# Ordering of the shared scratch tile in the mixer's output projection on the Vector engine

A Trainium2 kernel in raw Bass, reviewed for correctness before it was run.

## The reference

~~~python
import math
import jax, jax.numpy as jnp
from jax import lax
import numpy as np
D_MODEL = 1024
BATCH = 1
SEQ = 256
DEPTH = 2
HEAD_DIM = 64
CHUNK = 64
Q_BLOCK = 128
N_HEADS_A = 8
N_HEADS_B = 8
N_HEADS_C = 8
N_HEADS_D = 8
N_KV_D = 2
LEFT_CHUNKS_C = 8
REL_CLIP = 128
WINDOW_D = 128
WINDOW_CHUNKS_D = WINDOW_D // CHUNK
D_FF = 2816
D_PLE = 256
EPS = 1e-6
NEG = -1e30
A_W = N_HEADS_A * HEAD_DIM
B_W = N_HEADS_B * HEAD_DIM
C_W = N_HEADS_C * HEAD_DIM
D_W = N_HEADS_D * HEAD_DIM
KV_W = N_KV_D * HEAD_DIM
MIX_EVEN = A_W + B_W
MIX_ODD = C_W + D_W
IN_EVEN = 3 * A_W + N_HEADS_A + 3 * B_W
IN_ODD = 3 * C_W + D_W + 2 * KV_W
kernel_name = 'hybrid_streaming_fox_sb_chunk_swa'
def rmsnorm(x, g):
    xf = x.astype(jnp.float32)
    y = xf * lax.rsqrt(jnp.mean(xf * xf, axis=-1, keepdims=True) + EPS)
    return (y * g.astype(jnp.float32)).astype(x.dtype)
def swiglu(x, w_gu, w_down):
    g, u = jnp.split(x @ w_gu, 2, axis=-1)
    return (jax.nn.silu(g) * u) @ w_down
def split_cols(t, sizes):
    return jnp.split(t, [int(c) for c in np.cumsum(sizes)[:-1]], axis=-1)
def heads(t, n):
    b, s, _ = t.shape
    return t.reshape(b, s, n, HEAD_DIM).transpose(0, 2, 1, 3)
def unheads(t):
    b, n, s, hd = t.shape
    return t.transpose(0, 2, 1, 3).reshape(b, s, n * hd)
def forgetting_attention(q, k, v, f_logit, b_f):
    b, h, s, hd = q.shape
    nb = s // Q_BLOCK
    log_f = jax.nn.log_sigmoid(f_logit.astype(jnp.float32) + b_f.astype(jnp.float32))
    F = jnp.cumsum(log_f, axis=1).transpose(0, 2, 1)
    qb = q.reshape(b, h, nb, Q_BLOCK, hd).transpose(2, 0, 1, 3, 4)
    Fq = F.reshape(b, h, nb, Q_BLOCK).transpose(2, 0, 1, 3)
    kpos = jnp.arange(s)
    scale = HEAD_DIM ** -0.5
    def block(args):
        qi, Fi, bi = args
        qpos = bi * Q_BLOCK + jnp.arange(Q_BLOCK)
        logits = (jnp.einsum('bhqd,bhkd->bhqk', qi, k).astype(jnp.float32) * scale
                  + Fi[..., None] - F[:, :, None, :])
        logits = jnp.where(kpos[None, :] <= qpos[:, None], logits, NEG)
        w = jax.nn.softmax(logits, axis=-1)
        return jnp.einsum('bhqk,bhkd->bhqd', w.astype(v.dtype), v)
    out = lax.map(block, (qb, Fq, jnp.arange(nb)))
    return out.transpose(1, 2, 0, 3, 4).reshape(b, h, s, hd)
def stick_breaking_attention(q, k, v):
    b, h, s, hd = q.shape
    nb = s // Q_BLOCK
    qb = q.reshape(b, h, nb, Q_BLOCK, hd).transpose(2, 0, 1, 3, 4)
    kpos = jnp.arange(s)
    scale = HEAD_DIM ** -0.5
    def block(args):
        qi, bi = args
        qpos = bi * Q_BLOCK + jnp.arange(Q_BLOCK)
        z = jnp.einsum('bhqd,bhkd->bhqk', qi, k).astype(jnp.float32) * scale
        strict = kpos[None, :] < qpos[:, None]
        log_1m = jnp.where(strict, jax.nn.log_sigmoid(-z), 0.0)
        incl = lax.cumsum(log_1m, axis=3, reverse=True)
        excl = jnp.concatenate([incl[..., 1:], jnp.zeros_like(incl[..., :1])], axis=-1)
        a = jnp.where(strict, jnp.exp(jax.nn.log_sigmoid(z) + excl), 0.0)
        return jnp.einsum('bhqk,bhkd->bhqd', a.astype(v.dtype), v)
    out = lax.map(block, (qb, jnp.arange(nb)))
    return out.transpose(1, 2, 0, 3, 4).reshape(b, h, s, hd)
def chunk_band(t, n_left):
    b, h, s, hd = t.shape
    nc = s // CHUNK
    tp = jnp.pad(t.reshape(b, h, nc, CHUNK, hd), ((0, 0), (0, 0), (n_left, 0), (0, 0), (0, 0)))
    band = jnp.stack([tp[:, :, o:o + nc] for o in range(n_left + 1)], axis=3)
    return band.reshape(b, h, nc, (n_left + 1) * CHUNK, hd)
def band_geometry(nc, n_left):
    band = (n_left + 1) * CHUNK
    m = jnp.arange(band)
    rel = n_left * CHUNK + jnp.arange(CHUNK)[:, None] - m[None, :]
    valid = ((jnp.arange(nc)[:, None] - n_left) * CHUNK + m[None, :]) >= 0
    return rel, valid
def chunked_relbias_attention(q, k, v, rel_table):
    b, h, s, hd = q.shape
    nc = s // CHUNK
    qc = q.reshape(b, h, nc, CHUNK, hd)
    kb = chunk_band(k, LEFT_CHUNKS_C)
    vb = chunk_band(v, LEFT_CHUNKS_C)
    rel, valid = band_geometry(nc, LEFT_CHUNKS_C)
    bias = rel_table.astype(jnp.float32)[:, jnp.clip(rel, -REL_CLIP, REL_CLIP) + REL_CLIP]
    logits = (jnp.einsum('bhcqd,bhckd->bhcqk', qc, kb).astype(jnp.float32) * HEAD_DIM ** -0.5
              + bias[:, None])
    logits = jnp.where(valid[:, None, :], logits, NEG)
    w = jax.nn.softmax(logits, axis=-1)
    return jnp.einsum('bhcqk,bhckd->bhcqd', w.astype(v.dtype), vb).reshape(b, h, s, hd)
def sliding_window_gqa(q, k, v, sink):
    b, hq, s, hd = q.shape
    hkv = k.shape[1]
    g = hq // hkv
    nc = s // CHUNK
    qc = q.reshape(b, hkv, g, nc, CHUNK, hd)
    kb = chunk_band(k, WINDOW_CHUNKS_D - 1)
    vb = chunk_band(v, WINDOW_CHUNKS_D - 1)
    rel, valid = band_geometry(nc, WINDOW_CHUNKS_D - 1)
    slopes = jnp.exp2(-8.0 * jnp.arange(1, hq + 1, dtype=jnp.float32) / hq)
    alibi = (-slopes[:, None, None] * jnp.abs(rel).astype(jnp.float32)).reshape(hkv, g, 1, CHUNK, -1)
    logits = (jnp.einsum('bkgcqd,bkcmd->bkgcqm', qc, kb).astype(jnp.float32) * HEAD_DIM ** -0.5
              + alibi)
    logits = jnp.where(valid[:, None, :], logits, NEG)
    sink_l = jnp.broadcast_to(sink.astype(jnp.float32).reshape(hkv, g, 1, 1, 1), logits.shape[:-1] + (1,))
    w = jax.nn.softmax(jnp.concatenate([logits, sink_l], axis=-1), axis=-1)[..., :-1]
    return jnp.einsum('bkgcqm,bkcmd->bkgcqd', w.astype(v.dtype), vb).reshape(b, hq, s, hd)
def even_mixer(h, w_in, b_f, w_out):
    qa, ka, va, fa, qb, kb, vb = split_cols(h @ w_in, [A_W, A_W, A_W, N_HEADS_A, B_W, B_W, B_W])
    oa = forgetting_attention(heads(qa, N_HEADS_A), heads(ka, N_HEADS_A), heads(va, N_HEADS_A), fa, b_f)
    ob = stick_breaking_attention(heads(qb, N_HEADS_B), heads(kb, N_HEADS_B), heads(vb, N_HEADS_B))
    return jnp.concatenate([unheads(oa), unheads(ob)], axis=-1) @ w_out
def odd_mixer(h, w_in, rel_table, sink, w_out):
    qc, kc, vc, qd, kd, vd = split_cols(h @ w_in, [C_W, C_W, C_W, D_W, KV_W, KV_W])
    oc = chunked_relbias_attention(heads(qc, N_HEADS_C), heads(kc, N_HEADS_C), heads(vc, N_HEADS_C), rel_table)
    od = sliding_window_gqa(heads(qd, N_HEADS_D), heads(kd, N_KV_D), heads(vd, N_KV_D), sink)
    return jnp.concatenate([unheads(oc), unheads(od)], axis=-1) @ w_out
def setup_inputs(seed: int = 0) -> dict:
    key = jax.random.key(seed)
    ks = jax.random.split(key, 24)
    f32 = jnp.float32
    ne = (DEPTH + 1) // 2
    no = DEPTH // 2
    def w(k, shape, fan_in):
        return jax.random.normal(k, shape, f32) * fan_in ** -0.5
    def gain(k, shape):
        return 1.0 + 0.01 * jax.random.normal(k, shape, f32)
    return {
        'x': jax.random.normal(ks[0], (BATCH, SEQ, D_MODEL), f32),
        'p': jax.random.normal(ks[1], (DEPTH, BATCH, SEQ, D_PLE), f32),
        'ln_ffn1': gain(ks[2], (DEPTH, D_MODEL)),
        'w_ffn1_gu': w(ks[3], (DEPTH, D_MODEL, 2 * D_FF), D_MODEL),
        'w_ffn1_down': w(ks[4], (DEPTH, D_FF, D_MODEL), D_FF),
        'ln_mix': gain(ks[5], (DEPTH, D_MODEL)),
        'w_in_even': w(ks[6], (ne, D_MODEL, IN_EVEN), D_MODEL),
        'b_forget': 1.0 + 5.0 * jax.random.uniform(ks[7], (ne, N_HEADS_A), f32),
        'w_out_even': w(ks[8], (ne, MIX_EVEN, D_MODEL), MIX_EVEN),
        'w_in_odd': w(ks[9], (no, D_MODEL, IN_ODD), D_MODEL),
        'rel_bias': 0.1 * jax.random.normal(ks[10], (no, N_HEADS_C, 2 * REL_CLIP + 1), f32),
        'sinks': 0.5 * jax.random.normal(ks[11], (no, N_HEADS_D), f32),
        'w_out_odd': w(ks[12], (no, MIX_ODD, D_MODEL), MIX_ODD),
        'ln_ffn2': gain(ks[13], (DEPTH, D_MODEL)),
        'w_ffn2_gu': w(ks[14], (DEPTH, D_MODEL, 2 * D_FF), D_MODEL),
        'w_ffn2_down': w(ks[15], (DEPTH, D_FF, D_MODEL), D_FF),
        'ln_ple': gain(ks[16], (DEPTH, D_MODEL)),
        'w_ple_gate': w(ks[17], (DEPTH, D_MODEL, D_MODEL), D_MODEL),
        'w_ple_proj': w(ks[18], (DEPTH, D_PLE, D_MODEL), D_PLE),
        'ln_final': gain(ks[19], (D_MODEL,)),
    }
def reference(x, p, ln_ffn1, w_ffn1_gu, w_ffn1_down, ln_mix, w_in_even, b_forget, w_out_even,
              w_in_odd, rel_bias, sinks, w_out_odd, ln_ffn2, w_ffn2_gu, w_ffn2_down,
              ln_ple, w_ple_gate, w_ple_proj, ln_final):
    for i in range(DEPTH):
        j = i // 2
        x = x + 0.5 * swiglu(rmsnorm(x, ln_ffn1[i]), w_ffn1_gu[i], w_ffn1_down[i])
        h = rmsnorm(x, ln_mix[i])
        if i % 2 == 0:
            x = x + even_mixer(h, w_in_even[j], b_forget[j], w_out_even[j])
        else:
            x = x + odd_mixer(h, w_in_odd[j], rel_bias[j], sinks[j], w_out_odd[j])
        x = x + 0.5 * swiglu(rmsnorm(x, ln_ffn2[i]), w_ffn2_gu[i], w_ffn2_down[i])
        gate = jax.nn.sigmoid(rmsnorm(x, ln_ple[i]) @ w_ple_gate[i])
        x = x + gate * (p[i] @ w_ple_proj[i])
    return rmsnorm(x, ln_final)
_drawn_inputs = setup_inputs
def setup_inputs(seed=0):
    import zlib
    import numpy as np
    out = dict(_drawn_inputs(seed))
    spreads = {}
    factors = {'ln_ffn1': 8.0,
     'ln_mix': 8.0,
     'rel_bias': 31.774,
     'sinks': 7.806,
     'ln_ffn2': 8.0,
     'ln_ple': 64.0,
     'ln_final': 32.215}
    for name, (base, spread) in spreads.items():
        noise = np.random.default_rng([zlib.crc32(name.encode()), seed]).standard_normal(out[name].shape)
        drawn = base * np.exp(spread * noise) if base else spread * noise
        out[name] = __import__('jax').numpy.asarray(drawn.astype(out[name].dtype))
    for name, factor in factors.items():
        out[name] = (out[name] * factor).astype(out[name].dtype)
    return out
~~~

## The kernel before

This version failed with a data race:

~~~text
RaceCondition: Single-core race (core 0)
WRITE(tile_s) without proper synchronization with prior op READ(tile_s) which is DVE instruction #399, but this WRITE is only synchronized with DVE instructions through #398.
Prior Instruction I-3469 : DVE TensorTensor wait:S[tile_half]>=12 out=[dt.float32@xT_set+768:[[2048, 128], [1, 256]]] in=[dt.float32@ps_set+768:[[4096, 128], [1, 256]], dt.float32@tile_s_set:[[256, 128], [1, 256]]] op=AluOpType.add  update:S[half_resid]++1
Current Instruction I-3473 : DVE TensorTensor wait:S[tile_done]>=89 out=[dt.float32@tile_s_set:[[256, 128], [1, 256]]] in=[dt.float32@ps_set+1024:[[4096, 128], [1, 256]], dt.float32@xT_set+1024:[[2048, 128], [1, 256]]] op=AluOpType.add  update:S[tile_half]++1
~~~

Parts that the change does not touch are left out, as marked.

~~~python
from contextlib import ExitStack
import concourse.bass as bass
from concourse import mybir
ALU = mybir.AluOpType
ACT = mybir.ActivationFunctionType
AX_X = mybir.AxisListType.X
F32 = mybir.dt.float32
F32R = mybir.dt.float32r
BF16 = mybir.dt.bfloat16
I32 = mybir.dt.int32
P = 128
D_MODEL, SEQ, D_FF, D_PLE, DEPTH = 1024, 256, 2816, 256, 2
HD = 64
HEADS = 8
GROUP_W = HEADS * HD
CHUNK = 64
REL_CLIP = 128
KD = D_MODEL // P
KF = D_FF // P
KPLE = D_PLE // P
TOK = SEQ // P
EPS = 1e-6
BIG = 1e30
RING = 4
CH = KD * 256
CH_DOWN = (KF // 2) * P
LOGITS = 3 * P
MAGIC = 0x5F3759DF
NO_SIGN = 0x7FFFFFFF
SCALE = HD ** -0.5
# ... lines 31 to 71 left out
PLE_TILES = [("p", m) for m in range(KD)] + [("g", m) for m in range(KD)]
# ... lines 73 to 96 left out
def trunk(nc, x, p, ln_ffn1, w_ffn1_gu, w_ffn1_down, ln_mix, w_in_even, b_forget, w_out_even, w_in_odd,
# ... lines 98 to 108 left out
    rel_scratch = nc.dram_tensor("rel_scratch", [HEADS, 3 * P], F32)
    with ExitStack() as ctx:
        def sb(name, shape, dt):
            return ctx.enter_context(nc.sbuf_tensor(name, shape, dt))
        def sem(name):
            return ctx.enter_context(nc.semaphore(name))
# ... lines 115 to 118 left out
        with ExitStack() as region:
            osp = region.enter_context(nc.sbuf_tensor("osp", [P, KD, 2, SEQ], F32R))
            qT = region.enter_context(nc.sbuf_tensor("qT", [P, 8, SEQ], F32))
            kT = region.enter_context(nc.sbuf_tensor("kT", [P, 8, SEQ], F32))
            vN = region.enter_context(nc.sbuf_tensor("vN", [P, TOK, 2 * GROUP_W], F32))
        with ExitStack() as region:
            hankel = region.enter_context(nc.sbuf_tensor("hankel", [P, HEADS, 257], F32))
        with ExitStack() as region:
            xin = region.enter_context(nc.sbuf_tensor("xin", [P, TOK, D_MODEL], F32))
            gin = region.enter_context(nc.sbuf_tensor("gin", [P, P], F32))
            proj = region.enter_context(nc.sbuf_tensor("proj", [P, KD, SEQ], F32))
            yT = region.enter_context(nc.sbuf_tensor("yT", [P, KD, SEQ], F32))
            yN = region.enter_context(nc.sbuf_tensor("yN", [P, TOK, D_MODEL], F32))
            rel_sb = region.enter_context(nc.sbuf_tensor("rel_sb", [HEADS, 3 * P], F32))
        hff = sb("hff", [P, KF, 2, SEQ], F32R)
        with ExitStack() as region:
            xsB = region.enter_context(nc.sbuf_tensor("xsB", [P, KD, 2, SEQ], F32R))
        with ExitStack() as region:
            pin = region.enter_context(nc.sbuf_tensor("pin", [P, TOK, D_PLE], F32))
            region.enter_context(nc.sbuf_tensor("pin_pad", [P, 6 * 2 * SEQ - TOK * D_PLE], F32))
            psp = region.enter_context(nc.sbuf_tensor("psp", [P, KPLE, 2, SEQ], F32R))
# ... lines 140 to 178 left out
        ps = ctx.enter_context(nc.psum_tensor("ps", [P, 8, 512], F32))
        BANK_S, BANK_PT, BANK_F = 4, 6, 7
        BANK_O = (3, 7)
        BANK_COL, BANK_ROW = 7, 6
# ... lines 183 to 192 left out
        gu_silu, gu_prod, gu_hi, gu_lo = sem("gu_silu"), sem("gu_prod"), sem("gu_hi"), sem("gu_lo")
        resid, xs_hi, xs_lo = sem("resid"), sem("xs_hi"), sem("xs_lo")
        sq_ready, sq_added = sem("sq_ready"), sem("sq_added")
        col_done, row_done = sem("col_done"), sem("row_done")
# ... lines 197 to 199 left out
        wf_hi, wf_lo, fl_done, f_step, f_act = sem("wf_hi"), sem("wf_lo"), sem("fl_done"), sem("f_step"), sem("f_act")
        half_resid, tile_half = sem("half_resid"), sem("tile_half")
        fcum_done, fk_done, bias_ready = sem("fcum_done"), sem("fk_done"), sem("bias_ready")
        chunk_bias = sem("chunk_bias")
# ... lines 204 to 213 left out
        N_CONSTS, N_IDENT = 21, 2
        GU_START = 2
# ... lines 216 to 238 left out
        IN_TILES = [in_tiles(layer) for layer in range(DEPTH)]
        FIRST_SLOT = (12, 8)
        SLOTS = 2 * HEADS + 3
        PLE_UNITS = {"p": (0, 1, 0, 1, 0, 1, 0, 0), "g": (1, 1, 1, 1, 1, 1, 1, 0)}
# ... lines 243 to 250 left out
        def out_slots(layer, m):
            i = len(IN_TILES[layer]) - FIRST_SLOT[layer] + m
            return (i,) if i < SLOTS else ()
        def out_bank(layer, u):
            return (len(IN_TILES[layer]) - 8 + u) % 3
        def is_v(what):
# ... lines 257 to 326 left out
        def _(pool):
# ... lines 328 to 364 left out
            def squares(norm):
                for m in range(KD):
                    R = KD * norm + m
# ... lines 368 to 399 left out
        def _(act):
# ... lines 401 to 452 left out
            def new_stream(norm, m):
                R = KD * norm + m
                act.wait_ge(resid, R + 1)
                if norm < 8:
                    act.activation(stream(norm)[:, m, 0, :], xT[:, m], ACT.Copy, scale=gain(norm, m)).then_inc(xs_hi, 1)
# ... lines 458 to 604 left out
        def _(dve):
# ... lines 606 to 620 left out
                dve.wait_ge(tile_done, T)
                dve.wait_ge(gu_cross, F + 1)
                dve.tensor_tensor(cross[:], ps[:, b:b + 3:2, 0:SEQ], cross[:], ALU.add).then_inc(gu_sum, 1)
                dve.wait_ge(gu_sum, F + 1 + GU_START)
                dve.tensor_tensor(gate_n[:], cross[:], rstd[:].unsqueeze(1).broadcast_to([P, 2, SEQ]),
                                  ALU.mult).then_inc(gu_norm, 1)
                units[0]()
                dve.wait_ge(gu_silu, F + 1)
                dve.wait_ge(gu_norm, F + 1)
                dve.tensor_tensor(hidden[:], silu[:], gate_n[:, 1], ALU.mult).then_inc(gu_prod, 1)
                units[1]()
                dve.wait_ge(gu_prod, F + 1)
                dve.wait_ge(gu_hi, F + 1)
                dve.tensor_tensor(hff[:, f, 1, :], hidden[:], hff[:, f, 0, :].bitcast(F32), ALU.subtract).then_inc(gu_lo, 1)
            def gate_up(ph):
                F0, T0 = ph.F0, state["T"]
                advance(2 * (ph.c0 + RING))
                def straight(f):
                    def unit():
                        split_unit(ptr[0], phase_of(ptr[0]))
                        ptr[0] += 1
                    hidden_step(F0 + f, T0 + 4 * (f // 2) + f % 2 + 3, gu_bank(f), f, (unit, unit))
                for f in range(2):
                    straight(f)
                laps = (ph.chunks - 6) // RING
                with dve.Fori(0, laps) as i:
                    for j in range(RING):
                        f = 2 + j
                        units = tuple((lambda q=ptr[0] + 2 * j + h: split_unit(q, ph, lap=i)) for h in range(2))
                        hidden_step(F0 + f + RING * i, T0 + 4 * (f // 2) + f % 2 + 3 + 2 * RING * i, gu_bank(f),
                                    RING * i + f, units)
                ptr[0] += 2 * RING * laps
                for f in range(2 + RING * laps, KF):
                    straight(f)
                state["T"] += 2 * KF
            def next_tile():
                state["T"] += 1
                dve.wait_ge(tile_done, state["T"])
            def low_part(norm, m):
                R = KD * norm + m
                if norm == 8:
                    return
                dve.wait_ge(xs_hi, R + 1)
                xs = stream(norm)
                dve.wait_ge(resid, R + 1)
                dve.scalar_tensor_tensor(xs[:, m, 1, :], xT[:, m], gain(norm, m), xs[:, m, 0, :].bitcast(F32),
                                         ALU.mult, ALU.subtract).then_inc(xs_lo, 1)
            def inverse_root(norm):
                def step(ins):
                    state["n"] += 1
                    ins.then_inc(nstep, 1)
                    dve.wait_ge(nstep, state["n"])
                dve.wait_ge(col_done, norm + 1)
                step(dve.tensor_scalar(var[:], ps[:, BANK_COL, 0:TOK], 1.0 / D_MODEL, EPS, ALU.mult, ALU.add))
                step(dve.tensor_scalar(rcol[:].bitcast(I32), var[:].bitcast(I32), 1, None, ALU.logical_shift_right))
                step(dve.tensor_scalar(rcol[:].bitcast(I32), rcol[:].bitcast(I32), -1.0, float(MAGIC), ALU.mult, ALU.add))
                step(dve.tensor_scalar(nhalf[:], var[:], -0.5, None, ALU.mult))
                for _ in range(2):
                    step(dve.tensor_tensor(rtmp[:], rcol[:], rcol[:], ALU.mult))
                    step(dve.tensor_tensor(rtmp[:], rtmp[:], nhalf[:], ALU.mult))
                    step(dve.scalar_tensor_tensor(rcol[:], rtmp[:], 1.5, rcol[:], ALU.add, ALU.mult))
                step(dve.tensor_tensor(rtmp[:], rcol[:], rcol[:], ALU.mult))
                step(dve.tensor_tensor(rtmp[:], rtmp[:], nhalf[:], ALU.mult))
                last = dve.scalar_tensor_tensor(rcol[:], rtmp[:], 1.5, rcol[:], ALU.add, ALU.mult)
                last.then_inc(rcol_ready, 1)
                dve.wait_ge(rcol_ready, norm + 1)
                if norm == 8:
                    return
                for t in range(TOK):
                    dve.tensor_scalar(rdiag[:, t], ident[:], rcol[:, t:t + 1], None, ALU.mult).then_inc(rdiag_ready, 1)
                dve.wait_ge(row_done, norm + 1)
                dve.tensor_scalar(rstd[:], ps[:, BANK_ROW, 0:SEQ], -1.0, None, ALU.mult).then_inc(rstd_ready, 1)
                dve.wait_ge(rstd_ready, norm + 1)
            dve.memset(rtmp[:], 0.0).then_inc(gu_sum, GU_START)
            dve.wait_ge(gains_t, 1)
            dve.tensor_copy(gains[:], ps[:, 6, 0:(4 * DEPTH + 1) * KD]).then_inc(gains_ready, 1)
            dve.wait_ge(gains_ready, 1)
            for m in range(KD):
                dve.wait_ge(tile_done, m + 1)
                dve.tensor_copy(xT[:, m], ps[:, m % 4, 0:SEQ]).then_inc(resid, 1)
                if m:
                    low_part(0, m - 1)
                if m in (2, 5):
                    advance(ptr[0] + 1)
            low_part(0, KD - 1)
            advance(4)
            state["T"] = KD
            dve.wait_ge(consts, N_CONSTS)
            dve.tensor_scalar(dist_swa[:].bitcast(I32), dist_swa[:].bitcast(I32), NO_SIGN, None, ALU.bitwise_and).then_inc(dist_abs, 1)
            dve.wait_ge(in_small, 48)
            dve.tensor_scalar(nsink[:], nsink[:], -1.0, None, ALU.mult).then_inc(f_step, 1)
            dve.wait_ge(wf_hi, 1)
            dve.tensor_tensor(wf[:, 1], wf_raw[:], wf[:, 0].bitcast(F32), ALU.subtract).then_inc(wf_lo, 1)
            dve.wait_ge(in_rel, 16)
            dve.tensor_copy(rel_sb[:, 257:], rel_sb[:, 256:257].broadcast_to([HEADS, 3 * P - 257])).then_inc(rel_ext, 1)
            def down(ph, norm):
                for m in range(KD):
                    next_tile()
                    dve.scalar_tensor_tensor(tile_s[:], ps[:, m % 2, 0:SEQ], 0.5, xT[:, m], ALU.mult, ALU.add).then_inc(tile_half, 1)
                    state["h"] += 1
                    dve.wait_ge(tile_half, state["h"])
                    dve.scalar_tensor_tensor(xT[:, m], ps[:, m % 2, SEQ:], 0.5, tile_s[:], ALU.mult, ALU.add).then_inc(resid, 1)
                    if m < KD - 1:
                        advance(ptr[0] + 1)
                    low_part(norm, m)
                    if m < KD - 1:
                        advance(2 * (ph.c0 + 2 * m + 6))
            def forget_gate():
                fp = ps[:, BANK_F, 0:TOK * 2 * HEADS].rearrange("p (t s h) -> p t s h", t=TOK, s=2)
                dve.wait_ge(fl_done, 1)
                for t in range(TOK):
                    last = dve.scalar_tensor_tensor(fl[:, t], fp[:, t, 0], rcol[:, t:t + 1], bf[:], ALU.mult, ALU.add)
                last.then_inc(f_biased, 1)
                dve.wait_ge(f_biased, 1)
                for t in range(TOK):
                    last = dve.scalar_tensor_tensor(fl[:, t], fp[:, t, 1], rcol[:, t:t + 1], fl[:, t], ALU.mult, ALU.add)
                last.then_inc(f_biased, 1)
                dve.wait_ge(f_biased, 2)
                dve.tensor_scalar(fa[:].bitcast(I32), fl[:].bitcast(I32), NO_SIGN, None, ALU.bitwise_and).then_inc(f_step, 1)
                dve.wait_ge(f_act, 2)
                dve.scalar_tensor_tensor(logf[:], fl[:], 0.0, fa[:], ALU.min, ALU.subtract).then_inc(f_step, 1)
            def mixer_in(ph, norm):
                for n, (chunk, col, what, idx, scale) in enumerate(IN_TILES[ph.layer]):
                    if n == 0:
                        inverse_root(norm)
                    bank = in_bank(n)
                    next_tile()
                    if not is_v(what):
                        dst = (qT if what == "q" else kT)[:, idx, :]
                        dve.scalar_tensor_tensor(dst, ps[:, bank, 0:SEQ], scale, rstd[:], ALU.mult, ALU.mult).then_inc(qk_ready, 1)
                    if not slots(ph.layer, n):
                        advance(in_units(ph, n))
                    if ph.layer == 0 and n == 0:
                        forget_gate()
                    if ph.layer == 0 and n == 3:
                        dve.wait_ge(fcum_done, 1)
                        dve.tensor_copy(fcum[:], ps[:, BANK_F, 0:TOK * HEADS].rearrange("p (t h) -> p t h", t=TOK)).then_inc(f_step, 1)
                        dve.wait_ge(f_step, 4)
                    if ph.layer == 0 and 4 <= n < 4 + HEADS:
                        h = n - 4
                        dve.wait_ge(fk_done, h + 1)
                        fk = ps[:, BANK_S + h % 2, 0:SEQ]
                        dve.scalar_tensor_tensor(bias[:, h, 0:P], fk[:, 0:P], fcum[:, 0, h:h + 1], mask_causal[:, 0:P],
                                                 ALU.subtract, ALU.add)
                        dve.scalar_tensor_tensor(bias[:, h, P:], fk, fcum[:, 1, h:h + 1], mask_causal[:, P:],
                                                 ALU.subtract, ALU.add).then_inc(bias_ready, 1)
                    for i in slots(ph.layer, n):
                        attention_step(ph.layer, i, in_units(ph, n - 1))
            def attention_step(layer, i, units):
                first, n = 2 * HEADS * layer, 2 * HEADS
                if layer == 1 and i == 0:
                    dve.wait_ge(chunk_bias, 3)
                g = first + i
                s = g % 2
                if i < n:
                    _, group, h = heads[g]
                    dve.wait_ge(scores_done, g + 1)
                    S = ps[:, BANK_S + s, 0:LOGITS]
                    if g >= 2:
                        if is_sb[g - 2]:
                            dve.wait_ge(incl_done, stick_no[g - 2] + 1)
                        else:
                            dve.wait_ge(pt_done, soft_no[g - 2] + 1)
                    if not is_sb[g]:
                        if layer == 0:
                            dve.wait_ge(bias_ready, h + 1)
                        if g >= 3 * HEADS:
                            dve.wait_ge(swa_bias, h + 1)
                        B = bias_swa[:, h % 2] if g >= 3 * HEADS else bias[:, h]
                        start = nsink[:, h:h + 1] if g >= 3 * HEADS else 3e38
                        for t in range(TOK):
                            sl = slice(0, P) if t == 0 else slice(P, LOGITS)
                            dve.tensor_tensor_reduce(probs[:, s, sl], S[:, sl], B[:, sl], 1.0, start, ALU.add, ALU.min,
                                                     negmax[:, s, t:t + 1]).then_inc(logits_ready, 1)
                    else:
                        dve.tensor_scalar(probs[:, s].bitcast(I32), S.bitcast(I32), NO_SIGN, None, ALU.bitwise_and).then_inc(sb_abs, 1)
                advance(units)
                if i < n and not is_sb[g]:
                    def step(ins):
                        state["o"] += 1
                        ins.then_inc(norm_step, 1)
                        dve.wait_ge(norm_step, state["o"])
                    slot = g % 4
                    if g >= 3 * HEADS:
                        dve.wait_ge(exp_done, 2 * soft_no[3 * HEADS] + 4 * (g - 3 * HEADS + 1))
                        step(dve.tensor_tensor(rowsum[:, slot], rowsum[:, slot], sinkexp[:, slot], ALU.add))
                    else:
                        dve.wait_ge(exp_done, 2 * (soft_no[g] + 1))
                    step(dve.reciprocal(rinv[:, slot], rowsum[:, slot]))
                    for t, sl in ((0, slice(0, P)), (1, slice(P, LOGITS))):
                        last = dve.tensor_scalar(probs[:, g % 2, sl], probs[:, g % 2, sl], rinv[:, slot, t:t + 1], None, ALU.mult)
                    last.then_inc(probs_ready, 1)
                if i < n and is_sb[g]:
                    dve.wait_ge(sb_log, stick_no[g] + 1)
                    dve.scalar_tensor_tensor(probs[:, s], S, 0.0, probs[:, s], ALU.max, ALU.add).then_inc(sb_sp, 1)
                if 3 <= i and (g - 3) % 2 == 1:
                    pair = (g - 3) // 2
                    dve.wait_ge(os_hi, pair + 1)
                    dve.tensor_tensor(osp[:, pair % KD, 1, :], ps[:, BANK_O[pair % 2], 0:SEQ], osp[:, pair % KD, 0, :].bitcast(F32),
                                      ALU.subtract).then_inc(os_lo, 1)
            def add_tile(m, bank):
                dve.tensor_tensor(tile_s[:], ps[:, bank, 0:SEQ], xT[:, m], ALU.add).then_inc(tile_half, 1)
                state["h"] += 1
                dve.wait_ge(tile_half, state["h"])
                return dve.tensor_tensor(xT[:, m], ps[:, bank, SEQ:], tile_s[:], ALU.add)
            def mixer_out(ph, norm):
                for m in range(KD):
                    for i in out_slots(ph.layer, m):
                        attention_step(ph.layer, i, 2 * (ph.c0 + RING) - (m == 0))
                    next_tile()
                    add_tile(m, out_bank(ph.layer, m)).then_inc(half_resid, 1)
                    advance(2 * (ph.c0 + RING))
                for m in range(KD):
                    next_tile()
                    dve.wait_ge(half_resid, KD * ph.layer + m + 1)
                    add_tile(m, out_bank(ph.layer, KD + m)).then_inc(resid, 1)
                    if m:
                        low_part(norm, m - 1)
                    advance(2 * (ph.c0 + RING) + m // 2)
                low_part(norm, KD - 1)
                advance(2 * (ph.c0 + RING + 2))
                dve.wait_ge(p_hi, ph.layer + 1)
                dve.tensor_tensor(psp[:, :, 1, :], ps[:, 5, :].rearrange("p (k t) -> p k t", k=KPLE),
                                  psp[:, :, 0, :].bitcast(F32), ALU.subtract).then_inc(p_lo, 1)
            def ple(ph_proj, norm):
                layer = ph_proj.layer
                advance(2 * (ph_proj.c0 + 2))
                due = 0
                for kind, m in PLE_TILES:
                    if (kind, m) == ("p", 5):
                        inverse_root(norm - 1)
                    next_tile()
                    if kind == "g":
                        dve.tensor_tensor(tile_s[:], ps[:, ple_bank(kind, m), 0:SEQ], rstd[:], ALU.mult).then_inc(g_norm, 1)
                    if (kind, m) != ("g", KD - 1):
                        advance(ptr[0] + due)
                        due = PLE_UNITS[kind][m]
                    if kind == "g":
                        dve.wait_ge(proj_ready, KD * layer + m + 1)
                        dve.wait_ge(g_sig, KD * layer + m + 1)
                        dve.tensor_tensor(silu[:], silu[:], proj[:, m], ALU.mult).then_inc(g_prod, 1)
                        dve.wait_ge(g_prod, KD * layer + m + 1)
                        dve.tensor_tensor(xT[:, m], xT[:, m], silu[:], ALU.add).then_inc(resid, 1)
                        if m:
                            low_part(norm, m - 1)
                low_part(norm, KD - 1)
                advance(ptr[0] + due)
            norm = 1
            for n, ph in enumerate(phases):
                if ph.kind == "gu":
                    inverse_root(norm - 1)
                    gate_up(ph)
                elif ph.kind == "down":
                    down(ph, norm)
                    norm += 1
                elif ph.kind == "in":
                    mixer_in(ph, norm - 1)
                elif ph.kind == "out":
                    mixer_out(ph, norm)
                    norm += 1
                elif ph.kind == "proj":
                    ple(ph, norm)
                    norm += 1
            inverse_root(8)
            for t in range(TOK):
                dve.wait_ge(y_turned, t + 1)
                dve.tensor_scalar(yN[:, t, 0:512], ps[:, 4 + t, :], rcol[:, t:t + 1], None, ALU.mult).then_inc(y_low, 1)
        @block.tensor
        def _(pe):
            reader = {}
            def reuse(bank):
                if bank in reader:
                    pe.wait_ge(*reader[bank])
            def product(bank, weights, moving, first, last, ready=None):
                whi, wlo = weights
                if ready is not None:
                    pe.wait_ge(*ready)
                out_ = ps[:, bank, 0:SEQ]
                pe.matmul(out_, whi, moving[:, 0, :], start=first, stop=False)
                pe.matmul(out_, whi, moving[:, 1, :], start=False, stop=False)
                return pe.matmul(out_, wlo, moving[:, 0, :], start=False, stop=last)
            def wide_product(bank, weights, moving, first, last, ready=None):
                whi, wlo = weights
                if ready is not None:
                    pe.wait_ge(*ready)
                pe.matmul(ps[:, bank, :], whi, moving.rearrange("p s t -> p (s t)"), start=first, stop=False)
                return pe.matmul(ps[:, bank, SEQ:], wlo, moving[:, 0, :], start=False, stop=last)
            def chunk_w(slot, k, col, width=256):
                base = k * width + col
                return wsp[:, slot, 0, base:base + P], wsp[:, slot, 1, base:base + P]
            def tile8(bank, slot, col, xs, xs_base=None, sem_=None, form=product):
                for k in range(KD):
                    ready = (sem_, xs_base + k + 1) if xs_base is not None else None
                    mm = form(bank, chunk_w(slot, k, col), xs[:, k], k == 0, k == KD - 1, ready)
                mm.then_inc(tile_done, 1)
                return mm
            def column_sums(norm):
                pe.wait_ge(sq_added, KD * (norm + 1))
                if norm in (2, 6):
                    pe.wait_ge(os_lo, KD * (1 + norm // 6))
                for t in range(TOK):
                    mm = pe.matmul(ps[:, BANK_COL, t:t + 1], sqsum[:, t * P:(t + 1) * P], cumtri[:, 2 * P - 1:2 * P],
                                   start=True, stop=True)
                mm.then_inc(col_done, 1)
            def spread_rows(norm):
                if norm == 2 or norm == 6:
                    pe.wait_ge(pt_ready, soft_no[-1] + 1 if norm == 6 else HEADS)
                for t in range(TOK):
                    pe.wait_ge(rdiag_ready, 2 * norm + t + 1)
                    mm = pe.matmul(ps[:, BANK_ROW, t * P:(t + 1) * P], negones[:], rdiag[:, t], start=True, stop=True)
                mm.then_inc(row_done, 1)
            def chunk_ready(c, lap=0):
                pe.wait_ge(lo, 2 * c + 2 + 2 * RING * lap)
            def gate_up(ph, norm):
                c0, F0 = ph.c0, ph.F0
                xs = stream(norm)
                for r in range(2):
                    chunk_ready(c0 + r)
                    for n in range(2):
                        bank = 2 * r + n
                        reuse(bank)
                        tile8(bank, (c0 + r) % RING, n * P, xs, KD * norm if (r, n) == (0, 0) else None, xs_lo,
                              form=wide_product)
                        if (r, n) == (0, 0):
                            column_sums(norm)
                        if (r, n) == (1, 0):
                            spread_rows(norm)
                pe.wait_ge(rstd_ready, norm + 1)
                if ph.which == 1:
                    pe.wait_ge(p_lo, ph.layer + 1)
                with pe.Fori(0, (ph.chunks - 2) // RING) as i:
                    for r in range(RING):
                        c, pair = c0 + 2 + r, 1 + r // 2
                        chunk_ready(c, lap=i)
                        for n in range(2):
                            if r % 2 == 0:
                                pe.wait_ge(gu_sum, F0 + 2 * (pair - 2) + n + 1 + GU_START + RING * i)
                            tile8(gu_bank(2 * pair) + 2 * (r % 2) + n, c % RING, n * P, xs, form=wide_product)
                for b in range(4):
                    reader[b] = (gu_sum, F0 + KF - 1 + b % 2 + GU_START)
            def down(ph, norm):
                half = KF // 2
                R0 = KD * (norm + 1)
                def row_tile(m, lap=0):
                    bank = m % 2
                    for part in range(2):
                        c = ph.c0 + 2 * m + part
                        chunk_ready(c, lap)
                        for k in range(half):
                            f = part * half + k
                            ready = (gu_lo, ph.F0 + f + 1) if m == 0 else None
                            mm = wide_product(bank, chunk_w(c % RING, k, 0, P), hff[:, f], f == 0, f == KF - 1, ready)
                    mm.then_inc(tile_done, 1)
                for m in range(2):
                    reuse(m)
                    row_tile(m)
                with pe.Fori(0, KD // 2 - 1) as i:
                    for m in (2, 3):
                        pe.wait_ge(resid, R0 + m - 1 + 2 * i)
                        row_tile(m, lap=i)
                for b in range(2):
                    reader[b] = (resid, R0 + KD - 1 + b)
            def token_tile(out_, t, xs, weights):
                for k in range(KD):
                    w = weights(k)
                    xhi, xlo = xs[:, k, 0, t * P:(t + 1) * P], xs[:, k, 1, t * P:(t + 1) * P]
                    pe.matmul(out_, xhi, w[:, 0], start=k == 0, stop=False)
                    pe.matmul(out_, xhi, w[:, 1], start=False, stop=False)
                    mm = pe.matmul(out_, xlo, w[:, 0], start=False, stop=k == KD - 1)
                return mm
            def forget_logits(xs):
                pe.wait_ge(wf_lo, 1)
                for t in range(TOK):
                    out_ = ps[:, BANK_F, 2 * HEADS * t:2 * HEADS * (t + 1)]
                    for k in range(KD):
                        mm = pe.matmul(out_, xs[:, k, 0, t * P:(t + 1) * P], wf[:, :, k, :], start=k == 0, stop=True,
                                       skip_group_check=k > 0)
                        mm = pe.matmul(out_[:, 0:HEADS], xs[:, k, 1, t * P:(t + 1) * P], wf[:, 0, k, :], start=False,
                                       stop=True, skip_group_check=True)
                mm.then_inc(fl_done, 1)
            def forget_sums():
                tri, ones = cumtri[:, 0:P], cumtri[:, P:]
                pe.wait_ge(f_step, 3)
                pe.matmul(ps[:, BANK_F, 0:HEADS], tri, logf[:, 0], start=True, stop=True)
                pe.matmul(ps[:, BANK_F, HEADS:2 * HEADS], ones, logf[:, 0], start=True, stop=False)
                pe.matmul(ps[:, BANK_F, HEADS:2 * HEADS], tri, logf[:, 1], start=False, stop=True).then_inc(fcum_done, 1)
            def forget_keys(h):
                bank = BANK_S + h % 2
                if h >= 2:
                    pe.wait_ge(bias_ready, h - 1)
                pe.matmul(ps[:, bank, P:SEQ], logf[:, 1, h:h + 1].broadcast_to([P, P]), cumtri[:, 0:P], start=True, stop=True)
                pe.matmul(ps[:, bank, 0:SEQ], logf[:, 0, h:h + 1].broadcast_to([P, P]), cumtri[:], start=False, stop=True,
                          skip_group_check=True).then_inc(fk_done, 1)
            def mixer_in(ph, norm):
                xs = stream(norm)
                for n, (chunk, col, what, idx, scale) in enumerate(IN_TILES[ph.layer]):
                    bank, c = in_bank(n), ph.c0 + chunk
                    chunk_ready(c)
                    reuse(bank)
                    if what in "qk":
                        tile8(bank, c % RING, col, xs, KD * norm if n == 0 else None, xs_lo)
                    else:
                        t, w = (idx[2], 256) if what == "v" else (idx, P)
                        view = wsp[:, c % RING, :, 0:KD * 256].rearrange("p s (k n) -> p s k n", k=KD)
                        token_tile(ps[:, bank, 0:w], t, xs, lambda k: view[:, :, k, col:col + w]).then_inc(tile_done, 1)
                    reader[bank] = written(ph.layer, n)
                    if n == 0:
                        column_sums(norm)
                    if n == 2:
                        spread_rows(norm)
                        if ph.layer == 0:
                            forget_logits(xs)
                    if ph.layer == 0 and n == 3:
                        forget_sums()
                    if ph.layer == 0 and 4 <= n < 4 + HEADS:
                        forget_keys(n - 4)
                    for i in slots(ph.layer, n):
                        attention_step(ph.layer, i, norm)
            def scores(g):
                layer, group, h = heads[g]
                s, (rows, qt), kt = g % 2, head_q(g), head_k(g)
                S = ps[:, BANK_S + s]
# ... lines 1043 to 1132 left out
            def out_half(ph, m, half, norm):
                bank, c = out_bank(ph.layer, KD * half + m), ph.c0 + m // 2
                chunk_ready(c)
                reuse(bank)
# ... lines 1137 to 1140 left out
                mm.then_inc(tile_done, 1)
                reader[bank] = (half_resid, KD * ph.layer + m + 1) if half == 0 else (resid, KD * (norm + 1) + m + 1)
            def mixer_out(ph, norm):
                for m in range(KD):
# ... lines 1145 to 1177 left out
            G = (4 * DEPTH + 1) * KD
            pe.transpose(ps[:, 6, 0:G], gin[0:G, :], ident[0:G, 0:G]).then_inc(gains_t, 1)
            pe.wait_ge(in_x, 16 * TOK)
            for m in range(KD):
                if m >= 4:
                    pe.wait_ge(resid, m - 3)
                for t in range(TOK):
                    mm = pe.transpose(ps[:, m % 4, t * P:(t + 1) * P], xin[:, t, m * P:(m + 1) * P], ident[:])
                mm.then_inc(tile_done, 1)
                reader[m % 4] = (resid, m + 1)
            pe.wait_ge(consts, N_CONSTS)
            norm = 0
# ... lines 1190 to 1215 left out
_INS = ['x', 'p', 'ln_ffn1', 'w_ffn1_gu', 'w_ffn1_down', 'ln_mix', 'w_in_even', 'b_forget', 'w_out_even', 'w_in_odd',
        'rel_bias', 'sinks', 'w_out_odd', 'ln_ffn2', 'w_ffn2_gu', 'w_ffn2_down', 'ln_ple', 'w_ple_gate', 'w_ple_proj',
        'ln_final']
def kernel(**inputs):
# ... lines 1220 to 1225 left out
    for name in _INS:
        a = _np.ascontiguousarray(inputs[name])
        arrays[f"in_{name}_dram"] = a
        args.append(nc.dram_tensor(f"in_{name}_dram", a.shape, _mybir.dt.from_np(a.dtype), kind="ExternalInput").ap())
    args.append(nc.dram_tensor("out_0_dram", (1, SEQ, D_MODEL), _mybir.dt.float32, kind="ExternalOutput").ap())
# ... lines 1231 to 1234 left out
~~~

## The change

The mixer's output projection adds each PSUM tile into the residual in two steps through one scratch tile, `tile_s`, and this is done twice per column block: once for each half of the heads. The change makes each `add_tile` wait until the previous one's second step has completed before it overwrites `tile_s`. The caller passes the semaphore and count that mark that completion: `half_resid` in the first pass and `resid` in the second. One wait on `half_resid` between the passes replaces the per-tile wait in the second pass.

~~~diff
--- before.py
+++ after.py
@@ -817,9 +817,11 @@
                     pair = (g - 3) // 2
                     dve.wait_ge(os_hi, pair + 1)
                     dve.tensor_tensor(osp[:, pair % KD, 1, :], ps[:, BANK_O[pair % 2], 0:SEQ], osp[:, pair % KD, 0, :].bitcast(F32),
                                       ALU.subtract).then_inc(os_lo, 1)
-            def add_tile(m, bank):
+            def add_tile(m, bank, done):
+                if m:
+                    dve.wait_ge(*done)
                 dve.tensor_tensor(tile_s[:], ps[:, bank, 0:SEQ], xT[:, m], ALU.add).then_inc(tile_half, 1)
                 state["h"] += 1
                 dve.wait_ge(tile_half, state["h"])
                 return dve.tensor_tensor(xT[:, m], ps[:, bank, SEQ:], tile_s[:], ALU.add)
@@ -827,14 +829,14 @@
                 for m in range(KD):
                     for i in out_slots(ph.layer, m):
                         attention_step(ph.layer, i, 2 * (ph.c0 + RING) - (m == 0))
                     next_tile()
-                    add_tile(m, out_bank(ph.layer, m)).then_inc(half_resid, 1)
+                    add_tile(m, out_bank(ph.layer, m), (half_resid, KD * ph.layer + m)).then_inc(half_resid, 1)
                     advance(2 * (ph.c0 + RING))
+                dve.wait_ge(half_resid, KD * (ph.layer + 1))
                 for m in range(KD):
                     next_tile()
-                    dve.wait_ge(half_resid, KD * ph.layer + m + 1)
-                    add_tile(m, out_bank(ph.layer, KD + m)).then_inc(resid, 1)
+                    add_tile(m, out_bank(ph.layer, KD + m), (resid, KD * (norm + 1) + m)).then_inc(resid, 1)
                     if m:
                         low_part(norm, m - 1)
                     advance(2 * (ph.c0 + RING) + m // 2)
                 low_part(norm, KD - 1)
~~~

## The check

The check is the build for the chip, then a run in the instruction-level simulator with its race detector on. The run must end, and the outputs must be finite and agree with the reference within bounds. The ways it can end:

A. it passes
B. a data race: two accesses to the same memory (SBUF, PSUM or DRAM) that nothing orders, a PSUM bank conflict among them
C. a semaphore race: a wait that different increments can meet, or an increment or clear that is not ordered with a wait and can change what the wait sees
D. deadlock or hang: instructions wait on each other for ever, whether the build finds the cycle, the simulator stops, or the run times out
E. NaN or inf turns up in an output or on the way
F. wrong values: finite, but they differ from the reference by more than the check allows
G. a read of memory that was never written or still holds another tile's data, or an access out of bounds
H. the build refuses the kernel: no space, an operand or instruction that the hardware rules do not allow, or a check of the builder such as low-precision accumulation
I. the chip stops the program with an error

## The review, before the run

**The reported race.** The earlier report has the second instruction of `add_tile(3)` reading `tile_s` while the first instruction of `add_tile(4)` writes it, with Vector synchronized only through the `tile_half` instruction. Both are Vector instructions, and the detector wants a semaphore between them. A wait on the second instruction's own semaphore is the right kind of repair, so the counts decide the matter.

**First pass, `half_resid`.** Each layer adds 8 increments. Before tile m of layer L the count is 8L + m, and the wait is `(half_resid, KD * ph.layer + m)`. It is exact and already covered by earlier instructions. Tile 0 has no wait, but the previous reader of `tile_s` is in `down`, and `low_part` there waits on `resid` for that reader. Safe.

**Between the passes.** `dve.wait_ge(half_resid, KD * (ph.layer + 1))` asks for 8 in layer 0 and 16 in layer 1, both reached. It covers the reads of `tile_s` and the first-pass writes of `xT` that the second pass reads. Safe.

**Second pass, `resid`.** This place deserves the least trust. The wait is `(resid, KD * (norm + 1) + m)`, so the Vector engine's value of `norm` matters.
- Vector sets `norm = 1` before the phase loop. The initial load brings `resid` to 8.
- `down(ph, 1)` brings it to 16, then `norm` becomes 2.
- `mixer_in` is given `norm - 1` and adds nothing to `resid`.
- `mixer_out(ph, 2)` therefore starts its second pass with `resid` = 16.
- After tile 0 it is 17.
- Tile 1 waits for 8 * 3 + 1 = 25.

The neighbouring code confirms the base. `low_part(norm, m - 1)` in the same loop waits for `R + 1` = KD * norm + m, which is 17 at m = 1. The right count for the new wait is `KD * norm + m`.

The expression matches Tensor's `(resid, KD * (norm + 1) + m + 1)` in `out_half`. Tensor starts at `norm = 0` and runs one lower, so there the same form gives 16 + m + 1. On Vector it is a whole norm, 8 increments, too high.

**Can anything else raise `resid` to 25?** Every visible increment is on Vector: the load's `tensor_copy`, `down`, the second pass here, and `ple`. ACT's visible use is `act.wait_ge(resid, R + 1)`. Any foreign increments would also spoil the exact counts that Tensor, ACT and `low_part` rely on. The 25th increment belongs to tile 0 of the next `down`, which is later in Vector's own in-order program. Vector waits for itself.

**The rest of the machine.** Tensor can run ahead only until `reuse(bank)` asks for a `resid` value above 17, since the output tiles rotate over three banks. ACT stops at `new_stream(2, 1)`, which needs 18. Nothing frees Vector. Layer 1 has the same error: at norm 6 it would wait for 57 with 49 present.

**Could something fail earlier?** The old version ran to tile 4 of the first pass. On Vector, only tiles 4 to 7 and tile 0 of the second pass are new ground before the stall.
- `tile_s` and `xT` there are ordered by `half_resid` and `tile_half`.
- PSUM banks are protected by `reader[bank]`, which names the second add. That add follows the first through `tile_half`.
- `osp` for pairs 6 and 7 is written behind `os_hi`. Tensor's side of that is in omitted lines, so a small chance of a race remains.
- No shape, dtype or address changed, so the build has nothing new to refuse.
- Numerics are unchanged, and no output is reached.

**Chances.** A 2%, B 4%, C 1%, D 90%, E 0.5%, F 1%, G 0.5%, H 0.5%, I 0.5%.

Forecast: D.

## The result

The version deadlocked.

~~~text
DeadlockException: Deadlock detected!
simulate(): machine quiescent with 25 timeline(s) still parked — deadlock:
  core 0 I-10015: parked on SemWait { wait: SyncWait { sync_type: semaphore, id: 105, ant_name: Some("lo"), wait_mode: sem_ge_reg, wait_value: None, wait_reg: Some("SP_tmp_206") }, receive_overhead_ns: 0 }
  core 0 I-1403: parked on SemWait { wait: SyncWait { sync_type: semaphore, id: 127, ant_name: Some("resid"), wait_mode: sem_ge_imm, wait_value: Some(18), wait_reg: None }, receive_overhead_ns: 8 }
  core 0 I-1405: parked on DeviceAcquire { device: Engine { engine: Activation, component: WAIT_STAGE }, role: OTHER, parts: DeviceParts { mask: 65535, mode: 0 } }
  core 0 I-1407: parked on DeviceAcquire { device: Engine { engine: Activation, component: WAIT_STAGE }, role: OTHER, parts: DeviceParts { mask: 65535, mode: 0 } }
  core 0 I-3504: parked on SemWait { wait: SyncWait { sync_type: semaphore, id: 127, ant_name: Some("resid"), wait_mode: sem_ge_imm, wait_value: Some(25), wait_reg: None }, receive_overhead_ns: 7 }
  core 0 I-3506: parked on DeviceAcquire { device: Engine { engine: DVE, component: WAIT_STAGE }, role: OTHER, parts: DeviceParts { mask: 65535, mode: 0 } }
  core 0 I-3508: parked on DeviceAcquire { device: Engine { engine: DVE, component: WAIT_STAGE }, role: OTHER, parts: DeviceParts { mask: 65535, mode: 0 } }
  core 0 I-668: parked on SemWait { wait: SyncWait { sync_type: semaphore, id: 130, ant_name: Some("sq_ready"), wait_mode: sem_ge_imm, wait_value: Some(18), wait_reg: None }, receive_overhead_ns: 8 }
  core 0 I-7008: parked on DeviceAcquire { device: Engine { engine: PE, component: WAIT_STAGE }, role: OTHER, parts: DeviceParts { mask: 65535, mode: 0 } }
  core 0 I-7008: parked on SemWait { wait: SyncWait { sync_type: semaphore, id: 127, ant_name: Some("resid"), wait_mode: sem_ge_imm, wait_value: Some(18), wait_reg: None }, receive_overhead_ns: 29 }
  core 0 I-7009: parked on DeviceAcquire { device: Engine { engine: PE, component: WAIT_STAGE }, role: OTHER, parts: DeviceParts { mask: 65535, mode: 0 } }
  core 0 I-7010: parked on DeviceAcquire { device: Engine { engine: PE, component: WAIT_STAGE }, role: OTHER, parts: DeviceParts { mask: 65535, mode: 0 } }
  core 0 I-7011: parked on DeviceAcquire { device: Engine { engine: PE, component: WAIT_STAGE }, role: OTHER, parts: DeviceParts { mask: 65535, mode: 0 } }
  core 0 I-7012: parked on DeviceAcquire { device: Engine { engine: PE, component: WAIT_STAGE }, role: OTHER, parts: DeviceParts { mask: 65535, mode: 0 } }
[cut]
~~~

## The repair

A later version passed the same check. Against the failing version:

~~~diff
--- before.py
+++ after.py
@@ -829,19 +829,19 @@
                 for m in range(KD):
                     for i in out_slots(ph.layer, m):
                         attention_step(ph.layer, i, 2 * (ph.c0 + RING) - (m == 0))
                     next_tile()
                     add_tile(m, out_bank(ph.layer, m), (half_resid, KD * ph.layer + m)).then_inc(half_resid, 1)
                     advance(2 * (ph.c0 + RING))
                 dve.wait_ge(half_resid, KD * (ph.layer + 1))
                 for m in range(KD):
                     next_tile()
-                    add_tile(m, out_bank(ph.layer, KD + m), (resid, KD * (norm + 1) + m)).then_inc(resid, 1)
+                    add_tile(m, out_bank(ph.layer, KD + m), (resid, KD * norm + m)).then_inc(resid, 1)
                     if m:
                         low_part(norm, m - 1)
                     advance(2 * (ph.c0 + RING) + m // 2)
                 low_part(norm, KD - 1)
                 advance(2 * (ph.c0 + RING + 2))
                 dve.wait_ge(p_hi, ph.layer + 1)
                 dve.tensor_tensor(psp[:, :, 1, :], ps[:, 5, :].rearrange("p (k t) -> p k t", k=KPLE),
                                   psp[:, :, 0, :].bitcast(F32), ALU.subtract).then_inc(p_lo, 1)
             def ple(ph_proj, norm):
~~~

## Why

The fault is the count passed for the second pass of `mixer_out` on the Vector engine: `(resid, KD * (norm + 1) + m)`. Vector sets `norm = 1` before its phase loop, and the load has by then brought `resid` to KD = 8.

In layer 0, `down(ph, 1)` adds 8 and brings `resid` to 16, after which `norm` is 2. `mixer_in` adds nothing to `resid`, and the first pass of `mixer_out(ph, 2)` increments `half_resid`, not `resid`. The second pass therefore starts with `resid` = 16.

Tile 0 skips the new wait because of `if m:`, and its second add brings `resid` to 17. Tile 1 then waits for 8 * 3 + 1 = 25. The tool shows this at I-3504, which is parked on `resid` with `wait_value: Some(25)`.

In code order the waiter comes first. The next increments, 18 to 24, belong to tiles 1 to 7 of the same loop, all at or after the wait. The 25th belongs to tile 0 of the following `down`. All are later instructions on Vector, so Vector waits for work that lies behind its own wait.

The other parked engines agree with a count of 17. ACT's I-1403 waits for 18, which is the wait in `new_stream(2, 1)`. Tensor's I-7008 also waits for 18. That fits the reader entry for half 1, m = 1, met again when its bank comes round three tiles later. The `sq_ready` wait for 18 fits work that follows the stream. The lines behind that wait and behind SP's `lo` wait are left out, so their exact place is not settled. They need not be the cause, since Vector's wait cannot be met by any visible increment.

The repair changes one expression, to `(resid, KD * norm + m)`. Tile 1 now waits for 17, which tile 0 supplies, and tile 7 waits for 23, which tile 6 supplies. Each wait names the second add of the tile before, the last reader of `tile_s`. The overwrite is therefore ordered and the wait can always be met.

This cures the deadlock and keeps the protection against the original race. The wait is needed in this loop because `low_part(norm, m - 1)`, which also waits on `resid`, runs after `add_tile(m)` has already overwritten `tile_s`.

The repair leaves the `half_resid` counts, the wait between the passes and the `if m:` guard as they were. The later version passed with them, so they had nothing to do with the stall. Layer 1 had the same error, 57 wanted with 49 present, but that stage was never reached.

## On a chip

The fault would also hang a chip, because Vector would wait for an increment that, in the code shown, only its own later instructions give; that rests on the code and on the Trainium skill's page on debugging hangs, which lists unsatisfiable semaphore waits as a cause. Not run on a chip.

## The review in hindsight

The forecast D was right. The deciding step was to carry `resid` through Vector's phases with numbers: 16 before the second pass, 17 after tile 0, 25 asked at tile 1. The review then placed the 25th increment in the next `down`, behind the wait in the same engine's program. The tool printed 25 for Vector and 18 for ACT, as the review worked out, and Tensor's 18 fits its "above 17".

It also found the base in neighbouring code, `KD * norm + m`, which is exactly the later repair.

One sentence is loose. On the first pass it says the wait is "exact and already covered by earlier instructions". The increments do come earlier in the program, so the wait can be met. Their completion was not already ordered at tile 4, however: the original race report shows the overwrite of `tile_s` there synchronized only through the instruction before the reader. The first-pass wait does necessary work.

## What to carry to other kernels

When a repair adds a wait with a computed count, start from the initial value and count the increments up to the first trip that waits. If the missing increments lie later in the waiter's own in-order program and no other engine supplies them, the wait can never be met. When each engine keeps its own counter under one name, check where each starts: here Tensor's form of the `resid` count was one norm too high on Vector. A wait on the same semaphore nearby, such as the one in `low_part`, gives a quick check of the base.
